# A change to a kernel

A Trainium2 kernel in raw Bass. Each change is traced through the code before it is run; then its result is given, and at the end why.

## The inputs

From the reference program:

~~~python
D_MODEL = 2048
BATCH = 1
SEQ = 256
DEPTH = 1
CHUNK = 64
N_MIXERS = 3
HEAD_DIM = 64
ROPE_THETA = 10000.0
MAX_START_FRAME = 4096
RMS_EPS = 1e-6
SUBLN_EPS = 1e-5
MASK_VALUE = -1e30
SWA_WINDOW = 128
SWA_WINDOW_CHUNKS = SWA_WINDOW // CHUNK
SWA_Q_HEADS = D_MODEL // HEAD_DIM
SWA_KV_HEADS = 8
SWA_GROUP = SWA_Q_HEADS // SWA_KV_HEADS
DIFF_HEADS = D_MODEL // (2 * HEAD_DIM)
DIFF_Q_BLOCK = 128
RWKV_HEAD = 64
RWKV_HEADS = D_MODEL // RWKV_HEAD
RWKV_DECAY_LORA = 96
RWKV_AAA_LORA = 96
RWKV_GATE_LORA = 256
RWKV_LNX_EPS = 64e-5
FFN_HIDDEN = ((8 * D_MODEL // 3 + 255) // 256) * 256
N_SWA_LAYERS = (DEPTH + N_MIXERS - 1) // N_MIXERS
N_DIFF_LAYERS = (DEPTH + N_MIXERS - 2) // N_MIXERS
N_RWKV_LAYERS = DEPTH // N_MIXERS
kernel_name = "hybrid_swa_diff_rwkv7_adaln_sandwich"
~~~

The reference program's inputs, by name, type and shape:

~~~text
x: float32 [1, 256, 2048]
c: float32 [1, 2048]
positions: int32 [1, 256]
mod_w: float32 [1, 2048, 12288]
mod_b: float32 [1, 12288]
norm_g: float32 [1, 4, 2048]
ffn_w_in: float32 [1, 2048, 11264]
ffn_w_out: float32 [1, 5632, 2048]
swa_w_qkv: float32 [1, 2048, 3072]
swa_w_o: float32 [1, 2048, 2048]
swa_sinks: float32 [1, 32]
diff_w_qkv: float32 [0, 2048, 6144]
diff_w_o: float32 [0, 2048, 2048]
diff_lambda: float32 [0, 4, 64]
diff_subln_g: float32 [0, 128]
rwkv_mu: float32 [0, 6, 2048]
rwkv_w_rkv: float32 [0, 3, 2048, 2048]
rwkv_w_o: float32 [0, 2048, 2048]
rwkv_w0: float32 [0, 2048]
rwkv_w1: float32 [0, 2048, 96]
rwkv_w2: float32 [0, 96, 2048]
rwkv_a0: float32 [0, 2048]
rwkv_a1: float32 [0, 2048, 96]
rwkv_a2: float32 [0, 96, 2048]
rwkv_g1: float32 [0, 2048, 256]
rwkv_g2: float32 [0, 256, 2048]
rwkv_k_k: float32 [0, 2048]
rwkv_k_a: float32 [0, 2048]
rwkv_r_k: float32 [0, 32, 64]
rwkv_lnx_g: float32 [0, 2048]
rwkv_lnx_b: float32 [0, 2048]
~~~

## The kernel

This version passes the check below. Parts that the changes do not touch are left out, as marked.

~~~python
from contextlib import ExitStack
import concourse.bass as bass
from concourse import mybir
P = 128
F32 = mybir.dt.float32
F32R = mybir.dt.float32r
I32 = mybir.dt.int32
ACT = mybir.ActivationFunctionType
ALU = mybir.AluOpType
AX = mybir.AxisListType
D = 2048
T = 256
HB = T // P
KT = D // P
N = 512
NB = D // N
HD = 64
HALF = HD // 2
CHUNK = 64
QH = D // HD
KVH = 8
KVW = KVH * HD
F = 5632
FB = F // N
FT = F // P
SCALE = float(HD) ** -0.5
RMS_EPS = 1e-6
MASKED = -1e30
WP = 4
WRING = 4
SRING = 2
MP = 2
MPN = KT // MP
MRING = 4
G_KV, G_Q0, G_ATT, G_WO, G_F1 = 0, 8, 12, 28, 40
G_F2 = G_F1 + 2 * WP * FB
SH_M, SC_M, GT_M, SH_F, SC_F, GT_F = (NB * n for n in range(6))
PI_IN = 3.1415925
TWO_PI = (6.28125, 0.0019350051879882812, 3.0199188e-07)
ROUND = 12582912.0
def after(q, s, n=1):
    return q + (s + n) // 4, (s + n) % 4
def build(nc, x, cT, pos, invf, mod_w, modbT, gT, w_qkv, w_o, sinks, w_in, w_out, out):
    with ExitStack() as ctx:
        def sb(name, shape, dt=F32):
            return ctx.enter_context(nc.sbuf_tensor(name, shape, dt))
        def sem(name):
            return ctx.enter_context(nc.semaphore(name))
# ... lines 49 to 55 left out
        ident = sb("ident", [P, P])
        ones = sb("ones", [P, P])
        ccol = sb("ccol", [P, KT])
        gcol = sb("gcol", [P, 4, KT])
        mbias = sb("mbias", [P, 6 * KT])
        modT = sb("modT", [P, 6 * KT])
        acol = sb("acol", [P, KT])
        vcol = sb("vcol", [P, KT])
# ... lines 64 to 68 left out
        ssq = sb("ssq", [P, HB, NB])
# ... lines 70 to 79 left out
        ctx.enter_context(nc.sbuf_tensor("arena", [P, 80 * 256], F32))
        def at(name, kb, shape, dt=F32):
            return nc.alloc_sbuf_tensor_at(name, shape, dt, offset=base + int(kb * 1024))
# ... lines 83 to 101 left out
        grow = at("grow", 64, [P, D])
        diag1 = at("diag1", 72, [P, 8, P])
        junk = at("junk", 76, [P, N])
# ... lines 105 to 109 left out
        ps = ctx.enter_context(nc.psum_tensor("ps", [P, 8, N], F32))
# ... lines 111 to 115 left out
        joined, reduced, mod_added = sem("joined"), sem("reduced"), sem("mod_added")
# ... lines 117 to 135 left out
        vc, diag_done, diag_pe, grow_done = sem("vc"), sem("diag_done"), sem("diag_pe"), sem("grow_done")
        ysq, ychain, yms, yrs, z_done = sem("ysq"), sem("ychain"), sem("yms"), sem("yrs"), sem("z_done")
        x1_done, x1sq, n2_act, n2_dve, n2_pe = (sem(n) for n in ("x1_done", "x1sq", "n2_act", "n2_dve", "n2_pe"))
        hf2, hhi2, h2_ready, h2p_ready, a2 = (sem(n) for n in ("hf2", "hhi2", "h2_ready", "h2p_ready", "a2"))
# ... lines 140 to 148 left out
            def load_w(q, s, src, first=False):
                if not first:
                    for done in (hi_done, lo_done, lop_done):
                        sp.wait_ge(done, 4 * q + s - 3)
                sp.dma_start(raw[:, s], src).then_inc(w_loaded[s], 16)
            def load_m(n, j, col=None, first=False):
                if not first:
                    sp.wait_ge(acc_step, MP * (MPN * n + j - 3))
                c = n if col is None else col
                src = mod_w.rearrange("(j t p) n -> j p t n", p=P, t=MP)[j][:, :, bass.ds(c * N, N)]
                sp.dma_start(mraw[:, j % 4], src).then_inc(m_loaded[j % 4], 16)
            def block_src(w, r, col):
                return w.rearrange("(r t p) n -> r p t n", p=P, t=WP)[r][:, :, bass.ds(col, N)]
            sp.dma_start(ccol[:, :], cT).then_inc(c_in, 16)
            def load_first_w(g):
                load_w(g // 4, g % 4, block_src(w_qkv, g // 3, (D, D + KVW, 0)[g % 3]), first=g < 4)
# ... lines 165 to 210 left out
            def f1_ahead(i, with_mod):
                for u in range(2):
                    for s in range(4):
                        col = F + i * N if u == 0 else (i + 1) * N
                        load_w(11 + 2 * i + u, s, block_src(w_in, s, col))
                        if with_mod:
                            for j in F_MOD[4 * u + s]:
                                load_m(GT_F - 1 + i, j)
# ... lines 219 to 236 left out
        def _(act):
            A = nc.scalar.activation
            def hi(q, s):
                act.wait_ge(w_loaded[s], 16 * (q + 1))
                if not (isinstance(q, int) and 4 * q + s < SRING):
                    act.wait_ge(pe_done, 4 * q + s - 1)
                A(whi[:, s % 2], raw[:, s], ACT.Copy).then_inc(hi_done, 1)
# ... lines 244 to 264 left out
            def half_ready(sig, count, q, b):
                if b == 0:
                    act.wait_ge(sig, count)
                else:
                    act.wait_ge(pe_done, 4 * q + 4)
# ... lines 270 to 294 left out
            def normalise(i):
                act.wait_ge(r_ready, 2 * i + 2)
                for h in range(4):
                    s = s1[:, 1, h, CHUNK:]
                    p = A(s, s, ACT.Copy, scale=den[:, 1, 1, h:h + 1])
                p.then_inc(p_act, 1)
            def pT_out(i):
                for u in range(2):
                    for part in range(3):
                        act.wait_ge(pt_pe, 6 * i + 3 * u + part + 1)
                        A(pT[:, u, part].rearrange("p h t -> p (h t)"), ps[:, 3 + 2 * u + part if part else 2 + u],
                          ACT.Copy).then_inc(pt_act, 1)
            def oT_out(i):
                for u in range(2):
                    act.wait_ge(pv_pe, 2 * i + u + 1)
                    A(oThi[:, bass.ds(4 * i + 2 * u, 2)].rearrange("p a t -> p (a t)"), ps[:, 6 + u],
                      ACT.Copy).then_inc(oThi_done, 1)
            def attention(i, first, last):
                q = 3 + i
                hi(*after(q, 0))
                if not first:
                    normalise(i - 1)
                hi(*after(q, 1))
                if not first:
                    act.wait_ge(rope_c, i + 2)
                    pT_out(i - 1)
                hi(*after(q, 2))
                for e in range(2):
                    act.wait_ge(qk_pe, 3 * i + e + 1)
                    A(qT[:, 2 * e:2 * e + 2].rearrange("p a t -> p (a t)"), ps[:, 2 + e],
                      ACT.Copy).then_inc(qT_done, 1)
                act.wait_ge(qk_pe, 3 * i + 3)
                A(kT[:].rearrange("p u t -> p (u t)"), ps[:, 4], ACT.Copy).then_inc(kT_done, 1)
                if not first:
                    oT_out(i - 1)
                hi(*after(q, 3))
                probs(i, 0)
                if last:
                    probs(i, 1)
                    return
                def evac_q(b):
                    half_ready(half_done, i + 4, q, b)
                    A(qs[:, b], ps[:, b], ACT.Copy).then_inc(half_evac, 1)
                act.wait_ge(rope_c, i + 2)
                evac_q(0)
                probs(i, 1, between=lambda: evac_q(1))
            def evac_y(w):
                for b in range(HB):
                    half_ready(half_done, 7 + w, 6 + w, b)
                    yb = y[:, b, bass.ds(w * N, N)]
                    A(yb, ps[:, b], ACT.Copy).then_inc(half_evac, 1)
                    act.wait_ge(half_evac, 12 + 2 * w + b + 1)
                    if not (isinstance(w, int) and w == b == 0):
                        act.wait_ge(ysq, 2 * w + b)
                    A(junk[:, :], yb, ACT.Square, accum_out=ssq[:, b, bass.ds(w, 1)]).then_inc(ysq, 1)
            attention(0, True, False)
            with act.Fori(1, 3) as i:
                attention(i, False, False)
            attention(3, False, True)
            normalise(3)
            pT_out(3)
            oT_out(3)
            evac_y(0)
            def grow_evac(rnd, b0, n0):
                for e in range(2):
                    act.wait_ge(diag_pe, n0 + 2 * rnd + e + 1)
                    A(grow[:, (2 * rnd + e) * N:(2 * rnd + e + 1) * N], ps[:, b0 + e],
                      ACT.Copy).then_inc(grow_done, 1)
            with act.Fori(1, 3) as w:
                for s in range(4):
                    hi(*after(6 + w, s))
                evac_y(w)
            hi(9, 1)
            grow_evac(0, 2, 0)
            hi(9, 2)
            grow_evac(1, 2, 0)
            hi(9, 3)
            def squares_y3(b):
                half_ready(half_done, 10, 9, b)
                act.wait_ge(ysq, 6 + b)
                A(junk[:, :], ps[:, b], ACT.Square, accum_out=ssq[:, b, 3:4]).then_inc(ysq, 1)
            def squares_x1(b):
                for e in range(4):
                    cs = slice(e * N, (e + 1) * N)
                    act.wait_ge(x1_done, 4 * b + e + 1)
                    A(y[:, b, cs], x1[:, b, cs], ACT.Square, accum_out=ssq[:, b, e:e + 1]).then_inc(x1sq, 1)
            def h2_hi(*steps):
                for n in steps:
                    b, r = H2_STEPS[n]
                    act.wait_ge(hf2, n + 1)
                    A(hThi[:, 4 * r:4 * r + 4, b * P:(b + 1) * P],
                      hf[:, n % 2].rearrange("p (k t) -> p k t", t=P), ACT.Copy).then_inc(hhi2, 1)
            squares_y3(0)
            squares_x1(0)
            hi(10, 0)
            squares_y3(1)
            hi(10, 1)
            h2_hi(0, 1)
            squares_x1(1)
            act.wait_ge(yrs, 4)
            A(y[:, 1, 0:D // 2], x1[:, 1, 0:D // 2], ACT.Copy, scale=rstd[:, 3:4]).then_inc(n2_act, 1)
            h2_hi(2, 3, 4, 5, 6, 7)
            def f1(i, first, tail):
                q = 10 + 2 * i
                for u in range(2):
                    for s in range(4):
                        if tail and u == 1 and s == 3:
                            gk(0, 0)
                        if not (first and u == s == 0):
                            hi(*after(q + u, s))
                        if u == 0 and s == 1 and not first:
                            act.wait_ge(gu_pe, 2 * i - 1)
                            A(guT[:, bass.ds(4 * i - 4, 4), 0:P],
                              ps[:, 6].rearrange("p (k t) -> p k t", t=P), ACT.Copy).then_inc(guT_done, 1)
                        if u == 0 and s == 3:
                            if not first:
                                act.wait_ge(gu_done, 2 * i)
                            for b in range(HB):
                                half_ready(f_half, 2 * i + 1, q, b)
                                A(sg[:, b], ps[:, b], ACT.Silu).then_inc(silu_done, 1)
                        if tail and u == 1 and s in (0, 2):
                            grow_evac(s // 2, 4, 4)
            def gk(i, s):
                act.wait_ge(pe_done, G_F2 + 4 * i + s - 3)
                if isinstance(i, int) and i == 0 and s == 0:
                    act.wait_ge(guT_done, 2 * (FB - 1))
                A(hThi[:, s], guT[:, bass.ds(4 * i + s, 1)].rearrange("p k t -> p (k t)"),
                  ACT.Copy).then_inc(gk_hi, 1)
# ... lines 423 to 430 left out
            def f2(i, end=False):
                for s in range(4):
                    if s < 3:
                        gk(i, s + 1)
                        hi(*after(q2 + i, s))
                    elif not end:
                        gk(i + 1, 0)
                        hi(*after(q2 + i, s))
# ... lines 439 to 443 left out
            for b in range(HB):
                act.wait_ge(y2_half, b + 1)
                A(guT[:, 8 * b:8 * b + 8].rearrange("p k t -> p (k t)"),
                  ps[:, 4 * b:4 * b + 4].rearrange("p a n -> p (a n)"), ACT.Square,
                  accum_out=stat[:, 2 + b:3 + b]).then_inc(y2sq, 1)
        @block.vector
        def _(dve):
            V = nc.vector
            def lo(q, s):
                dve.wait_ge(hi_done, 4 * q + s + 1)
                V.tensor_tensor(wlo[:, s % 2, 0:2], raw[:, s, 0:2], whi[:, s % 2, 0:2].bitcast(F32),
                                ALU.subtract).then_inc(lo_done, 1)
            def mod(n, j, a, waits):
                dve.wait_ge(m_loaded[j % 4], 16 * (2 * n + j // 4 + 1))
                if j == 0 and waits is not None:
                    dve.wait_ge(reduced, waits)
                for t in range(MP):
                    k = MP * j + t
                    c = ccol[:, k:k + 1]
                    if k < 2:
                        ins = V.tensor_scalar(acc[:, a, t], mraw[:, j % 4, t], c, None, ALU.mult)
                    else:
                        dve.wait_ge(acc_step, KT * n + k - 1)
                        ins = V.scalar_tensor_tensor(acc[:, a, t], mraw[:, j % 4, t], c, acc[:, a, t],
                                                     ALU.mult, ALU.add)
                    ins.then_inc(acc_step, 1)
            def mod_add(n, bank=MCOL):
                dve.wait_ge(reduced, n + 1)
                V.tensor_tensor(modT[:, bass.ds(4 * n, 4)], ps[:, bank, 0:4], mbias[:, bass.ds(4 * n, 4)],
                                ALU.add).then_inc(mod_added, 1)
            count = [0]
            def link(ins):
                count[0] += 1
                ins.then_inc(setup, 1)
                dve.wait_ge(setup, count[0])
# ... lines 479 to 504 left out
            def first_mod(n, js):
                for j in js:
                    mod(n, j, n % 2, n - 1 if n >= 2 else None)
# ... lines 508 to 522 left out
            def h_lo(c):
                dve.wait_ge(hhi_done, c + 1)
                V.tensor_tensor(hTlo[:, 4 * c:4 * c + 4], nT[:, 4 * c:4 * c + 4],
                                hThi[:, 4 * c:4 * c + 4].bitcast(F32), ALU.subtract).then_inc(h_ready, 1)
            def rope_parts(n, half_count, dst):
                dve.wait_ge(half_evac, half_count)
                V.tensor_tensor(dst.rearrange("p b (h d) -> p b h d", d=HD),
                                qs[:].rearrange("p b (h d) -> p b h d", d=HD),
                                ropeC[:].unsqueeze(2).broadcast_to([P, HB, 8, HD]), ALU.mult).then_inc(rope_a, 1)
                yield
                dve.wait_ge(rope_a, n + 1)
                dve.wait_ge(rope_b, 2 * n + 2)
                V.tensor_tensor(dst, dst, rtmp[:], ALU.add).then_inc(rope_c, 1)
                yield
# ... lines 537 to 570 left out
            def max_and_sinks(i):
                def second(u):
                    V.tensor_tensor(s1[:, u, :, CHUNK:].rearrange("p (e m) k -> p e m k", e=2),
                                    ps[:, 4 + 2 * u:6 + 2 * u, 0:6 * CHUNK].rearrange("p e (m k) -> p e m k", m=2),
                                    mask[:].unsqueeze(1).unsqueeze(1).broadcast_to([P, 2, 2, 3 * CHUNK]),
                                    ALU.add).then_inc(sc_read, 1)
                def first_half(u):
                    V.tensor_tensor(s0[:, u].rearrange("p (e m) k -> p e m k", e=2),
                                    ps[:, 2:4, u * 256:(u + 1) * 256].rearrange("p e (m k) -> p e m k", m=2),
                                    mask[:, CHUNK:].unsqueeze(1).unsqueeze(1).broadcast_to([P, 2, 2, P]),
                                    ALU.add).then_inc(sc_read, 1)
# ... lines 582 to 587 left out
                for u in range(2):
# ... lines 589 to 597 left out
                    V.tensor_tensor(esink[:, u].rearrange("p b h -> p (b h)"),
                                    negm[:, u].rearrange("p b h -> p (b h)"),
                                    sinkp[:, bass.ds(16 * i + 8 * u, 8)], ALU.add).then_inc(es_sum, 1)
            def denominator(i, u):
                dve.wait_ge(p_exp, 2 * i + u + 1)
                dve.wait_ge(es_done, 2 * i + u + 1)
                V.tensor_tensor(den[:, u], den[:, u], esink[:, u], ALU.add).then_inc(den_sum, 1)
                dve.wait_ge(den_sum, 2 * i + u + 1)
                V.reciprocal(den[:, u], den[:, u]).then_inc(r_ready, 1)
            def oT_lo(i):
                for u in range(2):
                    dve.wait_ge(oThi_done, 2 * i + u + 1)
                    V.tensor_tensor(oTlo[:, bass.ds(4 * i + 2 * u, 2)].rearrange("p a t -> p (a t)"), ps[:, 6 + u],
                                    oThi[:, bass.ds(4 * i + 2 * u, 2)].rearrange("p a t -> p (a t)").bitcast(F32),
                                    ALU.subtract).then_inc(oT_ready, 1)
            def attention(i, first, last):
                q = 3 + i
                m1, m2 = 9 + 2 * i, 10 + 2 * i
                def m(which, *js):
                    for j in js:
                        n = m1 - 1 + which
                        mod(n, j, which % 2, n - 1)
                turned = rope_parts(1 + i, 2 * (3 + i), qr[:])
                next(turned)
                if not first:
                    denominator(i - 1, 1)
                lo(*after(q, 0))
                mod_add(8 + 2 * i, MCOL0 if first else MCOL2)
                next(turned)
                m(1, 0, 1, 2, 3, 4)
                lo(*after(q, 1))
                m(1, 5, 6, 7)
                lo(*after(q, 2))
                m(2, 0)
                if not first:
                    oT_lo(i - 1)
                mod_add(m1)
                m(2, 1, 2, 3)
                max_and_sinks(i)
                lo(*after(q, 3))
                m(2, 4)
                denominator(i, 0)
                m(2, 5)
                if last:
                    denominator(i, 1)
                m(2, 6, 7)
            attention(0, True, False)
            with dve.Fori(1, 3) as i:
                attention(i, False, False)
            attention(3, False, True)
            for j in range(4):
                mod(17, j, 1, 16)
            oT_lo(3)
            mod_add(16)
            for j in range(4, 8):
                mod(17, j, 1, 16)
            V.tensor_tensor(vcol[:, :], modT[:, 2 * KT:3 * KT], gcol[:, 1], ALU.mult).then_inc(vc, 1)
            with dve.Fori(1, 3) as w:
                for s, js in enumerate(((0, 1), (2, 3, 4), (5, 6, 7), ())):
                    lo(*after(6 + w, s))
                    if s == 0:
                        mod_add(16 + w)
                    for j in js:
                        mod(17 + w, j, 0, 17 + w)
            mod_add(19)
            dve.wait_ge(mod_added, 20)
            V.scalar_tensor_tensor(acol[:, :], modT[:, 4 * KT:5 * KT], 1.0, gcol[:, 2], ALU.add,
                                   ALU.mult).then_inc(a2, 1)
            def gate(cols, count):
                dve.wait_ge(grow_done, count)
                V.tensor_tensor(y[:, :, cols], y[:, :, cols],
                                grow[:, cols].unsqueeze(1).broadcast_to([P, HB, cols.stop - cols.start]),
                                ALU.mult).then_inc(z_done, 1)
            def z_last(b):
                dve.wait_ge(ysq, 7 + b)
                V.tensor_tensor(y[:, b, 3 * N:], ps[:, b], grow[:, 3 * N:], ALU.mult).then_inc(z_done, 1)
            def norm_y(b):
                dve.wait_ge(ysq, 7 + b)
                V.tensor_scalar(stat[:, 6 + b:7 + b], ssq[:, b, 3:4], 1.0 / D, stat[:, 4 + b:5 + b], ALU.mult,
                                ALU.add).then_inc(yms, 1)
            def residual(b):
                dve.wait_ge(z_done, 3 + b)
                dve.wait_ge(yrs, 2 * b + 1)
                for e in range(4):
                    cs = slice(e * N, (e + 1) * N)
                    V.scalar_tensor_tensor(x1[:, b, cs], y[:, b, cs], rstd[:, b:b + 1], x1[:, b, cs], ALU.mult,
                                           ALU.add).then_inc(x1_done, 1)
                dve.wait_ge(x1sq, 4 * b + 4)
                V.tensor_reduce(stat[:, b:b + 1], ssq[:, b], AX.X, ALU.add).then_inc(ychain, 1)
                dve.wait_ge(ychain, 3 + b)
                V.tensor_scalar(stat[:, 8 + b:9 + b], stat[:, b:b + 1], 1.0 / D, RMS_EPS, ALU.mult,
                                ALU.add).then_inc(yms, 1)
            def norm_x1(b, e):
                dve.wait_ge(yrs, 2 * b + 2)
                cs = slice(e * D // 2, (e + 1) * D // 2)
                V.tensor_scalar(y[:, b, cs], x1[:, b, cs], rstd[:, 2 + b:3 + b], None, ALU.mult).then_inc(n2_dve, 1)
            def h2_mod(*steps):
                for n in steps:
                    b, r = H2_STEPS[n]
                    dve.wait_ge(n2_pe, 4 * b + r + 1)
                    if n >= 2:
                        dve.wait_ge(h2p_ready if n % 2 else h2_ready, n // 2)
                    for t in range(4):
                        k = 4 * r + t
                        ins = V.tensor_scalar(hf[:, n % 2, t * P:(t + 1) * P],
                                              ps[:, H2_BANKS[4 * b + r], t * P:(t + 1) * P],
                                              acol[:, k:k + 1], modT[:, 3 * KT + k:3 * KT + k + 1],
                                              ALU.mult, ALU.add)
                    ins.then_inc(hf2, 1)
            def h2_lo(n):
                b, r = H2_STEPS[n]
                dve.wait_ge(hhi2, n + 1)
                V.tensor_tensor(hTlo[:, 4 * r:4 * r + 4, b * P:(b + 1) * P],
                                hf[:, n % 2].rearrange("p (k t) -> p k t", t=P),
                                hThi[:, 4 * r:4 * r + 4, b * P:(b + 1) * P].bitcast(F32),
                                ALU.subtract).then_inc(h2_ready, 1)
            lo(9, 1)
            dve.wait_ge(half_evac, 16)
            dve.wait_ge(ysq, 4)
            gate(slice(0, 2 * N), 2)
            lo(9, 2)
            dve.wait_ge(ysq, 6)
            gate(slice(2 * N, 3 * N), 4)
            V.tensor_reduce(stat[:, 12:14], ssq[:, :, 0:3], AX.X, ALU.add).then_inc(ychain, 1)
            dve.wait_ge(ychain, 1)
            V.tensor_scalar(stat[:, 4:6], stat[:, 12:14], 1.0 / D, RMS_EPS, ALU.mult, ALU.add).then_inc(ychain, 1)
            dve.wait_ge(ychain, 2)
            lo(9, 3)
            dve.wait_ge(x1_in, 32)
            dve.wait_ge(a2, 1)
            norm_y(0)
            z_last(0)
            residual(0)
            norm_x1(0, 0)
            norm_x1(0, 1)
            lo(10, 0)
            norm_y(1)
            z_last(1)
            h2_mod(0)
            h2_mod(1)
            h2_lo(0)
            lo(10, 1)
            residual(1)
            norm_x1(1, 1)
            h2_mod(2, 3)
            h2_lo(2)
            h2_mod(4, 5)
            h2_lo(4)
            h2_mod(6, 7)
            h2_lo(6)
            def f1(i, first, with_mod, tail):
                q = 10 + 2 * i
                for u in range(2):
                    for s in range(4):
                        if tail and u == 1 and s == 3:
                            gk_low(0, 0)
                        if not (first and u == s == 0):
                            lo(*after(q + u, s))
                        if u == 0 and s == 1 and not first:
                            dve.wait_ge(gu_pe, 2 * i)
                            V.tensor_copy(guT[:, bass.ds(4 * i - 4, 4), P:2 * P],
                                          ps[:, 7].rearrange("p (k t) -> p k t", t=P)).then_inc(guT_done, 1)
                        if with_mod:
                            for j in F_MOD[4 * u + s]:
                                mod(GT_F - 1 + i, j, 0, GT_F - 1 + i)
                if with_mod:
                    mod_add(GT_F - 1 + i)
                for b in range(HB):
                    if b == 0:
                        dve.wait_ge(f_half, 2 * i + 2)
                    else:
                        dve.wait_ge(pe_done, 4 * (q + 1) + 4)
                    dve.wait_ge(silu_done, 2 * i + b + 1)
                    V.tensor_tensor(gu[:, b], sg[:, b], ps[:, 2 + b], ALU.mult).then_inc(gu_done, 1)
            def gk_low(i, s):
                dve.wait_ge(gk_hi, 4 * i + s + 1)
                V.tensor_tensor(hTlo[:, s], guT[:, bass.ds(4 * i + s, 1)].rearrange("p k t -> p (k t)"),
                                hThi[:, s].bitcast(F32), ALU.subtract).then_inc(gk_lo, 1)
            f1(0, True, False, False)
            with dve.Fori(1, 5) as i:
                f1(i, False, True, False)
            dve.wait_ge(mod_added, 24)
            dve.wait_ge(diag_done, 2)
            V.tensor_tensor(vcol[:, :], modT[:, 5 * KT:6 * KT], gcol[:, 3], ALU.mult).then_inc(vc, 1)
            with dve.Fori(5, FB - 1) as i:
                f1(i, False, False, False)
# ... lines 784 to 788 left out
            def f2(i, end=False):
                for s in range(4):
                    if s < 3:
                        gk_low(i, s + 1)
                        lo(*after(q2 + i, s))
                    elif not end:
                        gk_low(i + 1, 0)
                        lo(*after(q2 + i, s))
# ... lines 797 to 800 left out
            for b in range(HB):
                dve.wait_ge(y2sq, b + 1)
                V.tensor_scalar(stat[:, 10 + b:11 + b], stat[:, 2 + b:3 + b], 1.0 / D, RMS_EPS, ALU.mult,
                                ALU.add).then_inc(y2ms, 1)
                dve.wait_ge(y2rs, b + 1)
                for e in range(4):
# ... lines 807 to 817 left out
        def _(pool):
            G = nc.gpsimd
            def lo(q, s):
                pool.wait_ge(hi_done, 4 * q + s + 1)
                G.tensor_tensor(wlo[:, s % 2, 2:4], raw[:, s, 2:4], whi[:, s % 2, 2:4].bitcast(F32),
                                ALU.subtract).then_inc(lop_done, 1)
            def inv_root(dst, src, done):
                G.tensor_tensor(dst, src, mhalf[:, :], ALU.pow).then_inc(done, 1)
# ... lines 826 to 833 left out
            def join(n, a):
                pool.wait_ge(acc_step, KT * (n + 1))
                G.tensor_tensor(acc[:, a, 0], acc[:, a, 0], acc[:, a, 1], ALU.add).then_inc(joined, 1)
            def rope(n, half_count):
                pool.wait_ge(half_evac, half_count)
                x4 = qs[:].rearrange("p b (h d) -> p b h d", d=HD)
                t4 = rtmp[:].rearrange("p b (h d) -> p b h d", d=HD)
                for a, b in ((0, HALF), (HALF, 0)):
                    G.tensor_tensor(t4[:, :, :, a:a + HALF], x4[:, :, :, b:b + HALF],
                                    ropeS[:, :, a:a + HALF].unsqueeze(2).broadcast_to([P, HB, 8, HALF]),
                                    ALU.mult).then_inc(rope_b, 1)
            for c in range(4):
# ... lines 846 to 851 left out
                join(2 * c + 1, 1)
            pool.wait_ge(tables, 1)
            for g in (9, 10, 11):
                lo(g // 4, g % 4)
# ... lines 856 to 858 left out
            def normalise(i, u):
                pool.wait_ge(r_ready, 2 * i + u + 1)
                G.tensor_tensor(s0[:, u], s0[:, u], den[:, u, 0].unsqueeze(2).broadcast_to([P, 4, P]),
                                ALU.mult).then_inc(p_pool, 1)
                if u == 0:
                    p = s1[:, u, :, CHUNK:]
                    G.tensor_tensor(p, p, den[:, u, 1].unsqueeze(2).broadcast_to([P, 4, 3 * CHUNK]),
                                    ALU.mult).then_inc(p_pool, 1)
            def attention(i, first, last):
                q = 3 + i
                rope(1 + i, 2 * (3 + i))
                if not first:
                    normalise(i - 1, 1)
                lo(*after(q, 0))
                lo(*after(q, 1))
                if first:
                    pool.wait_ge(rope_c, 1)
                else:
                    pool.wait_ge(qk_pe, 3 * i)
                for twin in range(2):
                    G.tensor_copy(kst[:, :, :, twin], kr[:, :, bass.ds(2 * i * HD, 2 * HD)]
                                  .rearrange("p b (h d) -> p b h d", d=HD)).then_inc(k_staged, 1)
                join(9 + 2 * i, 1)
                lo(*after(q, 2))
                if first:
                    pool.wait_ge(half_evac, 4)
                else:
                    pool.wait_ge(pv_pe, 2 * i)
                G.tensor_copy(vst[:], vr[:, :, bass.ds(2 * i * HD, 2 * HD)]
                              .rearrange("p b (h d) -> p b h d", d=HD)).then_inc(v_staged, 1)
                lo(*after(q, 3))
                normalise(i, 0)
                if last:
                    normalise(i, 1)
                join(10 + 2 * i, 0)
            attention(0, True, False)
            with pool.Fori(1, 3) as i:
                attention(i, False, False)
            attention(3, False, True)
            join(17, 1)
            def diagonals(dst, rnd):
                for k in range(8):
                    ins = G.tensor_scalar(dst[:, k], ident[:, :], vcol[:, 8 * rnd + k:8 * rnd + k + 1], None,
                                          ALU.mult)
                ins.then_inc(diag_done, 1)
            with pool.Fori(1, 3) as w:
                for s in range(4):
                    lo(*after(6 + w, s))
                    if s == 2:
                        join(17 + w, 0)
            pool.wait_ge(vc, 1)
            diagonals(diag1, 0)
            for s in range(2):
                lo(*after(9, s))
            pool.wait_ge(diag_pe, 2)
            diagonals(diag1, 1)
            lo(9, 3)
            def rstds(n):
                pool.wait_ge(yms, n + 1)
                dst, src = n % 2 * 2 + n // 2, 6 + n % 2 * 2 + n // 2
                inv_root(rstd[:, dst:dst + 1], stat[:, src:src + 1], yrs)
            def h2_lo(n):
                b, r = H2_STEPS[n]
                pool.wait_ge(hhi2, n + 1)
                G.tensor_tensor(hTlo[:, 4 * r:4 * r + 4, b * P:(b + 1) * P],
                                hf[:, n % 2].rearrange("p (k t) -> p k t", t=P),
                                hThi[:, 4 * r:4 * r + 4, b * P:(b + 1) * P].bitcast(F32),
                                ALU.subtract).then_inc(h2p_ready, 1)
            rstds(0)
            rstds(1)
            lo(10, 0)
            rstds(2)
            lo(10, 1)
            h2_lo(1)
            rstds(3)
            for n in (3, 5, 7):
                h2_lo(n)
            def f1(i, first, with_mod):
                for u in range(2):
                    for s in range(4):
                        if not (first and u == s == 0):
                            lo(*after(10 + 2 * i + u, s))
                        if with_mod and (u, s) == (1, 1):
                            join(GT_F - 1 + i, 0)
            f1(0, True, False)
            with pool.Fori(1, 5) as i:
                f1(i, False, True)
            with pool.Fori(5, FB - 1) as i:
                f1(i, False, False)
            for s in range(4):
                lo(*after(10 + 2 * (FB - 1), s))
            pool.wait_ge(vc, 2)
            diagonals(diag3, 0)
            for s in range(2):
                lo(*after(11 + 2 * (FB - 1), s))
            pool.wait_ge(diag_pe, 6)
            diagonals(diag3, 1)
            for s in range(2, 4):
# ... lines 957 to 963 left out
            for b in range(HB):
                pool.wait_ge(y2ms, b + 1)
                inv_root(rstd[:, 4 + b:5 + b], stat[:, 10 + b:11 + b], y2rs)
        @block.tensor
        def _(pe):
            mm = nc.tensor.matmul
            def split_ready(q, s):
                for done in (hi_done, lo_done, lop_done):
                    pe.wait_ge(done, 4 * q + s + 1)
            def three(dst, hi, lo, s, n, start, stop):
                mm(dst, hi, whi[:, s % 2, n], start=start, stop=False)
                mm(dst, hi, wlo[:, s % 2, n], start=False, stop=False)
                return mm(dst, lo, whi[:, s % 2, n], start=False, stop=stop)
            def project(q, s, hT, lT, bank, half_sig, bank_free=None, slot=None, halves=(0, 1)):
                r = s if slot is None else slot
                split_ready(q, r)
                for b in halves:
                    if s == 0 and bank_free is not None:
                        pe.wait_ge(bank_free[0], bank_free[1] + b)
                    for t in range(WP):
                        k = WP * s + t
                        last = three(ps[:, bank + b], hT[:, k, b * P:(b + 1) * P], lT[:, k, b * P:(b + 1) * P],
                                     r, t, k == 0, k == KT - 1)
                    if s == 3 and b == 0:
                        last.then_inc(half_sig, 1)
                if 1 in halves:
                    last.then_inc(pe_done, 1)
            def turn(dst, src):
                return nc.tensor.transpose(dst, src, ident[:, :])
            def reduce(n, a, bank=MCOL, col=0):
                pe.wait_ge(joined, n + 1)
                if not (col or isinstance(n, int) and n == 0):
                    pe.wait_ge(mod_added, n)
                for f in range(4):
                    last = mm(ps[:, bank, col + f:col + f + 1], acc[:, a, 0, f * P:(f + 1) * P], ones[:, 0:1],
                              start=True, stop=True)
                last.then_inc(reduced, 1)
# ... lines 1001 to 1017 left out
            def p_turned(i, added):
                for u in range(2):
                    pe.wait_ge(p_pool, 3 * i + 2 * u + 1)
                    for h in range(4):
                        t = turn(ps[:, 2 + u, h * P:(h + 1) * P], s0[:, u, h])
                    t.then_inc(pt_pe, 1)
                    if u == 0:
                        pe.wait_ge(p_pool, 3 * i + 2)
                    else:
                        pe.wait_ge(p_act, i + 1)
                    for part in range(2):
                        if u == part == 1:
                            pe.wait_ge(mod_added, added)
                        for h in range(4):
                            t = turn(ps[:, 4 + 2 * u + part, h * P:(h + 1) * P],
                                     s1[:, u, h, part * P:(part + 1) * P])
                        t.then_inc(pt_pe, 1)
            def outputs(i):
                pe.wait_ge(pt_act, 6 * i + 6)
                pe.wait_ge(v_staged, i + 1)
                for u in range(2):
                    for e in range(2):
                        o = ps[e * HD:(e + 1) * HD, 6 + u].rearrange("p (m b t) -> p m b t", m=2, b=HB)
                        heads = slice(2 * e, 2 * e + 2)
                        mm(o[:, :, 0], vst[:, 0, u], pT[:, u, 0, heads], start=True, stop=True)
                        mm(o[:, :, 1], vst[:, 0, u], pT[:, u, 1, heads], start=True, stop=False)
                        t = mm(o[:, :, 1], vst[:, 1, u], pT[:, u, 2, heads], start=False, stop=True)
                    t.then_inc(pv_pe, 1)
            def attention(i, first, last):
                q = 3 + i
                hT, lT = (oThi, oTlo) if last else (hThi, hTlo)
                def piece(s, halves=(0, 1)):
                    if last:
                        pe.wait_ge(oT_ready, 2 * s + 2)
                    project(q, s, hT, lT, 0, half_done, (half_evac, 2 * (3 + i) - 1), halves=halves)
                piece(0)
                if not first:
                    pe.wait_ge(sc_read, 4 * i)
                    reduce(8 + 2 * i, 0, MCOL2)
                    p_turned(i - 1, 9 + 2 * i)
                piece(1)
                pe.wait_ge(rope_c, 2 + i)
                if not first:
                    pe.wait_ge(pt_act, 6 * i)
                for pr in range(4):
                    for b in range(HB):
                        t = turn(ps[:, 2 + pr // 2, ((pr % 2) * 2 + b) * P:((pr % 2) * 2 + b + 1) * P],
                                 qr[:, b, pr * P:(pr + 1) * P])
                    if pr % 2:
                        t.then_inc(qk_pe, 1)
                pe.wait_ge(k_staged, 2 * i + 2)
                for u in range(2):
                    for b in range(HB):
                        t = turn(ps[:, 4, (2 * u + b) * P:(2 * u + b + 1) * P],
                                 kst[:, b, u].rearrange("p c d -> p (c d)"))
                t.then_inc(qk_pe, 1)
                if not first:
                    outputs(i - 1)
                piece(2, (0,))
                reduce(9 + 2 * i, 1)
                pe.wait_ge(qT_done, 2 * i + 2)
                pe.wait_ge(kT_done, i + 1)
                for u in range(2):
                    if not first:
                        pe.wait_ge(oT_ready, 2 * (i - 1) + u + 1)
                    for e in range(2):
                        rows = slice(e * HD, (e + 1) * HD)
                        if u == 0 and e == 1:
                            pe.wait_ge(mod_added, 10 + 2 * i)
                        for m in range(2):
                            pr = 2 * u + m
                            mm(ps[:, 2 + e, (2 * u + m) * P:(2 * u + m + 1) * P], qT[rows, pr, 0:P],
                               kT[rows, u, 0:P], start=True, stop=True)
                            t = mm(ps[:, 4 + 2 * u + e, m * 192:(m + 1) * 192], qT[rows, pr, P:2 * P],
                                   kT[rows, u, CHUNK:], start=True, stop=True)
                    t.then_inc(sc_pe, 1)
                piece(2, (1,))
                if last:
                    pe.wait_ge(sc_read, 4 * i + 4)
                    p_turned(i, 10 + 2 * i)
                    outputs(i)
                    reduce(10 + 2 * i, 0)
                piece(3)
            attention(0, True, False)
            with pe.Fori(1, 3) as i:
                attention(i, False, False)
            attention(3, False, True)
            reduce(17, 1)
            def spread(src, rnd, bank, n0):
                pe.wait_ge(diag_done, n0 // 2 + rnd + 1)
                for e in range(2):
                    for k in range(4):
                        t = mm(ps[:, bank + e, k * P:(k + 1) * P], ones[:, :], src[:, 4 * e + k],
                               start=True, stop=True)
                    t.then_inc(diag_pe, 1)
            with pe.Fori(1, 3) as w:
                for s in range(4):
                    project(6 + w, s, oThi, oTlo, 0, half_done, (half_evac, 2 * (6 + w) - 1))
                reduce(17 + w, 0)
            def project9(s, halves=(0, 1)):
                project(9, s, oThi, oTlo, 0, half_done, (half_evac, 17), halves=halves)
            project9(0)
            spread(diag1, 0, 2, 0)
            project9(1)
            pe.wait_ge(grow_done, 2)
            spread(diag1, 1, 2, 0)
            for b in range(HB):
                for s in (2, 3):
                    project9(s, (b,))
            def norm_turn(b):
                for r in range(4):
                    if b == 0:
                        pe.wait_ge(n2_dve, r // 2 + 1)
                    elif r // 2:
                        pe.wait_ge(n2_dve, 3)
# ... lines 1133 to 1135 left out
                    if bank == 2:
                        pe.wait_ge(grow_done, 4)
                    if b == 1 and bank in H2_BANKS[0:4]:
                        pe.wait_ge(hf2, H2_STEPS.index((0, H2_BANKS.index(bank))) + 1)
                    if b == 0 and bank == MCOL:
                        pe.wait_ge(mod_added, 20)
                    for t in range(4):
                        k = 4 * r + t
                        last = turn(ps[:, bank, t * P:(t + 1) * P], y[:, b, k * P:(k + 1) * P])
                    last.then_inc(n2_pe, 1)
            norm_turn(0)
            def gu_turn(i):
                for b in range(HB):
                    pe.wait_ge(gu_done, 2 * (i - 1) + b + 1)
                    for t in range(4):
                        last = turn(ps[:, 6 + b, t * P:(t + 1) * P], gu[:, b, t * P:(t + 1) * P])
                    last.then_inc(gu_pe, 1)
            def f1(i, first, with_mod, tail):
                q = 10 + 2 * i
                if first:
                    for pair in ((0, 1), (2, 3)):
                        for b in range(HB):
                            if b == 1 and pair == (0, 1):
                                norm_turn(1)
                            for s in pair:
                                n = H2_STEPS.index((b, s))
                                pe.wait_ge(h2p_ready if n % 2 else h2_ready, n // 2 + 1)
                                project(q, s, hThi, hTlo, 0, f_half, halves=(b,))
                else:
                    for s in range(4):
                        project(q, s, hThi, hTlo, 0, f_half, (silu_done, 2 * i - 1))
                        if s == 1:
                            gu_turn(i)
                for s in range(4):
                    project(q + 1, s, hThi, hTlo, 2, f_half, None if first else (gu_done, 2 * i - 1))
                    if with_mod and s == 2:
                        reduce(GT_F - 1 + i, 0)
                    if tail and s == 0:
                        spread(diag3, 0, 4, 4)
                    if tail and s == 2:
                        pe.wait_ge(grow_done, 6)
                        spread(diag3, 1, 4, 4)
# ... lines 1178 to 1210 left out
SETUP_ANGLES = 17
F_MOD = [(0, 1), (2,), (3,), (4, 5), (6,), (7,), (), ()]
H2_STEPS = [(0, 0), (0, 1), (1, 0), (1, 1), (0, 2), (0, 3), (1, 2), (1, 3)]
H2_BANKS = [4, 5, 6, 7, 2, 3, 4, 5]
def kernel(**inputs):
# ... lines 1216 to 1219 left out
    def cols(a):
        return np.ascontiguousarray(a.reshape(-1, P).T)
# ... lines 1222 to 1243 left out
    for name, a in arrays.items():
        feed[f"in_{name}"] = a
        args.append(nc.dram_tensor(f"in_{name}", a.shape, mb.dt.from_np(a.dtype), kind="ExternalInput").ap())
    args.append(nc.dram_tensor("out_0", (T, D), mb.dt.float32, kind="ExternalOutput").ap())
# ... lines 1248 to 1251 left out
~~~

## The check

Each version is built for the chip and then run in the instruction-level simulator with its race detector on. The run must end, and the outputs must be finite and agree with the reference within bounds. A version can fail by a data race, a semaphore race, a deadlock, NaN or inf, wrong values, a read of memory that it has not written, or a refusal by the build. The simulator fills memory that was never written with NaN and refuses most reads of bytes that still belong to an earlier tile. The race detector takes semaphore waits and drains, with what follows from them, as order. Queue order serves between TensorE's matmuls and transposes, except in the row-tile case below; on another engine it does not order a compute instruction's write after an earlier compute instruction's read, whatever the distance. It also counts as data races, when nothing orders them, two engines on one PSUM bank and 32-partition quadrant, reads included; two matmuls from different row tiles of one tiling mode into one bank and quadrant; and two Pool instructions in which different Q7 cores both read or both write the same 16 partitions, the cores being counted from each operand's start partition. A wait on an engine's compute instruction covers its earlier compute instructions. Most reads of SBUF or PSUM bytes last written under another tensor's name are refused, padding included.

## Change 1, to the kernel above

~~~diff
--- before.py
+++ after.py
@@ -358,21 +358,19 @@
             def grow_evac(rnd, b0, n0):
                 for e in range(2):
                     act.wait_ge(diag_pe, n0 + 2 * rnd + e + 1)
-                    A(grow[:, (2 * rnd + e) * N:(2 * rnd + e + 1) * N], ps[:, b0 + e],
+                    A(grow[:, bass.ds((2 * rnd + e) * N, N)], ps[:, b0 + e],
                       ACT.Copy).then_inc(grow_done, 1)
             with act.Fori(1, 3) as w:
                 for s in range(4):
                     hi(*after(6 + w, s))
+                    if s == 1:
+                        grow_evac(w - 1, 2, 0)
                 evac_y(w)
-            hi(9, 1)
-            grow_evac(0, 2, 0)
-            hi(9, 2)
-            grow_evac(1, 2, 0)
-            hi(9, 3)
+            for s in range(1, 4):
+                hi(9, s)
             def squares_y3(b):
                 half_ready(half_done, 10, 9, b)
-                act.wait_ge(ysq, 6 + b)
-                A(junk[:, :], ps[:, b], ACT.Square, accum_out=ssq[:, b, 3:4]).then_inc(ysq, 1)
+                A(y[:, b, 3 * N:], ps[:, b], ACT.Square, accum_out=ssq[:, b, 3:4]).then_inc(ysq, 1)
             def squares_x1(b):
                 for e in range(4):
                     cs = slice(e * N, (e + 1) * N)
@@ -393,14 +391,16 @@
             squares_x1(1)
             act.wait_ge(yrs, 4)
             A(y[:, 1, 0:D // 2], x1[:, 1, 0:D // 2], ACT.Copy, scale=rstd[:, 3:4]).then_inc(n2_act, 1)
-            h2_hi(2, 3, 4, 5, 6, 7)
+            h2_hi(2, 3, 4, 5)
+            hi(10, 2)
+            h2_hi(6, 7)
             def f1(i, first, tail):
                 q = 10 + 2 * i
                 for u in range(2):
                     for s in range(4):
                         if tail and u == 1 and s == 3:
                             gk(0, 0)
-                        if not (first and u == s == 0):
+                        if not (first and u == 0 and s < 2):
                             hi(*after(q + u, s))
                         if u == 0 and s == 1 and not first:
                             act.wait_ge(gu_pe, 2 * i - 1)
@@ -645,24 +645,20 @@
             with dve.Fori(1, 3) as i:
                 attention(i, False, False)
             attention(3, False, True)
+            V.tensor_tensor(vcol[:, :], modT[:, 2 * KT:3 * KT], gcol[:, 1], ALU.mult).then_inc(vc, 1)
             for j in range(4):
                 mod(17, j, 1, 16)
             oT_lo(3)
             mod_add(16)
             for j in range(4, 8):
                 mod(17, j, 1, 16)
-            V.tensor_tensor(vcol[:, :], modT[:, 2 * KT:3 * KT], gcol[:, 1], ALU.mult).then_inc(vc, 1)
             with dve.Fori(1, 3) as w:
-                for s, js in enumerate(((0, 1), (2, 3, 4), (5, 6, 7), ())):
+                for s, js in enumerate(((0, 1, 2), (3, 4), (5, 6), (7,))):
                     lo(*after(6 + w, s))
                     if s == 0:
                         mod_add(16 + w)
                     for j in js:
-                        mod(17 + w, j, 0, 17 + w)
-            mod_add(19)
-            dve.wait_ge(mod_added, 20)
-            V.scalar_tensor_tensor(acol[:, :], modT[:, 4 * KT:5 * KT], 1.0, gcol[:, 2], ALU.add,
-                                   ALU.mult).then_inc(a2, 1)
+                        mod(17 + w, j, 1, 17 + w)
             def gate(cols, count):
                 dve.wait_ge(grow_done, count)
                 V.tensor_tensor(y[:, :, cols], y[:, :, cols],
@@ -682,6 +678,8 @@
                     cs = slice(e * N, (e + 1) * N)
                     V.scalar_tensor_tensor(x1[:, b, cs], y[:, b, cs], rstd[:, b:b + 1], x1[:, b, cs], ALU.mult,
                                            ALU.add).then_inc(x1_done, 1)
+                if b == 1:
+                    lo(10, 1)
                 dve.wait_ge(x1sq, 4 * b + 4)
                 V.tensor_reduce(stat[:, b:b + 1], ssq[:, b], AX.X, ALU.add).then_inc(ychain, 1)
                 dve.wait_ge(ychain, 3 + b)
@@ -714,7 +712,7 @@
             lo(9, 1)
             dve.wait_ge(half_evac, 16)
             dve.wait_ge(ysq, 4)
-            gate(slice(0, 2 * N), 2)
+            gate(slice(0, 2 * N), 4)
             lo(9, 2)
             dve.wait_ge(ysq, 6)
             gate(slice(2 * N, 3 * N), 4)
@@ -723,6 +721,10 @@
             V.tensor_scalar(stat[:, 4:6], stat[:, 12:14], 1.0 / D, RMS_EPS, ALU.mult, ALU.add).then_inc(ychain, 1)
             dve.wait_ge(ychain, 2)
             lo(9, 3)
+            mod_add(19)
+            dve.wait_ge(mod_added, 20)
+            V.scalar_tensor_tensor(acol[:, :], modT[:, 4 * KT:5 * KT], 1.0, gcol[:, 2], ALU.add,
+                                   ALU.mult).then_inc(a2, 1)
             dve.wait_ge(x1_in, 32)
             dve.wait_ge(a2, 1)
             norm_y(0)
@@ -730,20 +732,21 @@
             residual(0)
             norm_x1(0, 0)
             norm_x1(0, 1)
+            h2_mod(0)
             lo(10, 0)
             norm_y(1)
+            h2_lo(0)
+            h2_mod(1)
             z_last(1)
-            h2_mod(0)
-            h2_mod(1)
-            h2_lo(0)
-            lo(10, 1)
             residual(1)
             norm_x1(1, 1)
             h2_mod(2, 3)
             h2_lo(2)
             h2_mod(4, 5)
             h2_lo(4)
-            h2_mod(6, 7)
+            h2_mod(6)
+            lo(10, 2)
+            h2_mod(7)
             h2_lo(6)
             def f1(i, first, with_mod, tail):
                 q = 10 + 2 * i
@@ -751,7 +754,7 @@
                     for s in range(4):
                         if tail and u == 1 and s == 3:
                             gk_low(0, 0)
-                        if not (first and u == s == 0):
+                        if not (first and u == 0 and s < 2):
                             lo(*after(q + u, s))
                         if u == 0 and s == 1 and not first:
                             dve.wait_ge(gu_pe, 2 * i)
@@ -897,22 +900,18 @@
             attention(3, False, True)
             join(17, 1)
             def diagonals(dst, rnd):
-                for k in range(8):
-                    ins = G.tensor_scalar(dst[:, k], ident[:, :], vcol[:, 8 * rnd + k:8 * rnd + k + 1], None,
-                                          ALU.mult)
-                ins.then_inc(diag_done, 1)
+                G.tensor_tensor(dst[:], ident[:].unsqueeze(1).broadcast_to([P, 8, P]),
+                                vcol[:, bass.ds(8 * rnd, 8)].unsqueeze(2).broadcast_to([P, 8, P]),
+                                ALU.mult).then_inc(diag_done, 1)
+            pool.wait_ge(vc, 1)
             with pool.Fori(1, 3) as w:
-                for s in range(4):
+                lo(*after(6 + w, 0))
+                diagonals(diag1, w - 1)
+                for s in range(1, 4):
                     lo(*after(6 + w, s))
-                    if s == 2:
-                        join(17 + w, 0)
-            pool.wait_ge(vc, 1)
-            diagonals(diag1, 0)
-            for s in range(2):
-                lo(*after(9, s))
-            pool.wait_ge(diag_pe, 2)
-            diagonals(diag1, 1)
-            lo(9, 3)
+                join(17 + w, 1)
+            for s in range(1, 4):
+                lo(9, s)
             def rstds(n):
                 pool.wait_ge(yms, n + 1)
                 dst, src = n % 2 * 2 + n // 2, 6 + n % 2 * 2 + n // 2
@@ -931,12 +930,14 @@
             lo(10, 1)
             h2_lo(1)
             rstds(3)
-            for n in (3, 5, 7):
-                h2_lo(n)
+            h2_lo(3)
+            h2_lo(5)
+            lo(10, 2)
+            h2_lo(7)
             def f1(i, first, with_mod):
                 for u in range(2):
                     for s in range(4):
-                        if not (first and u == s == 0):
+                        if not (first and u == 0 and s < 2):
                             lo(*after(10 + 2 * i + u, s))
                         if with_mod and (u, s) == (1, 1):
                             join(GT_F - 1 + i, 0)
@@ -1073,7 +1074,8 @@
                 t.then_inc(qk_pe, 1)
                 if not first:
                     outputs(i - 1)
-                piece(2, (0,))
+                if not last:
+                    piece(2, (0,))
                 reduce(9 + 2 * i, 1)
                 pe.wait_ge(qT_done, 2 * i + 2)
                 pe.wait_ge(kT_done, i + 1)
@@ -1091,7 +1093,7 @@
                             t = mm(ps[:, 4 + 2 * u + e, m * 192:(m + 1) * 192], qT[rows, pr, P:2 * P],
                                    kT[rows, u, CHUNK:], start=True, stop=True)
                     t.then_inc(sc_pe, 1)
-                piece(2, (1,))
+                piece(2, (0, 1) if last else (1,))
                 if last:
                     pe.wait_ge(sc_read, 4 * i + 4)
                     p_turned(i, 10 + 2 * i)
@@ -1102,7 +1104,6 @@
             with pe.Fori(1, 3) as i:
                 attention(i, False, False)
             attention(3, False, True)
-            reduce(17, 1)
             def spread(src, rnd, bank, n0):
                 pe.wait_ge(diag_done, n0 // 2 + rnd + 1)
                 for e in range(2):
@@ -1113,14 +1114,15 @@
             with pe.Fori(1, 3) as w:
                 for s in range(4):
                     project(6 + w, s, oThi, oTlo, 0, half_done, (half_evac, 2 * (6 + w) - 1))
-                reduce(17 + w, 0)
+                    if s == 0:
+                        reduce(16 + w, 1)
+                    if s == 1:
+                        spread(diag1, w - 1, 2, 0)
             def project9(s, halves=(0, 1)):
                 project(9, s, oThi, oTlo, 0, half_done, (half_evac, 17), halves=halves)
             project9(0)
-            spread(diag1, 0, 2, 0)
             project9(1)
-            pe.wait_ge(grow_done, 2)
-            spread(diag1, 1, 2, 0)
+            reduce(19, 1)
             for b in range(HB):
                 for s in (2, 3):
                     project9(s, (b,))
~~~

### Trace

**Step 1. Hunks.**
- ACT: `grow_evac` takes a register offset and moves into `Fori(1,3)` at s==1 (`diag_pe`, `grow_done`, banks 2/3).
- ACT: `squares_y3` writes `y[:, b, 3N:]`, not `junk`, and its `ysq` wait goes.
- ACT: `hi(10,2)` moves between `h2_hi(5)` and `h2_hi(6)`; f1's skip widens.
- DVE: `vcol` comes earlier; mods are regrouped; mods 18 and 19 use `acc` slot 1; `mod_add(19)` and `acol` follow `lo(9,3)`; `lo(10,1)` sits inside `residual(1)`; the first gate waits for 4; the h2 steps are reordered, with `lo(10,2)` among them.
- Pool: `diagonals` is one broadcast `tensor_tensor`, now in the loop; joins 18 and 19 use slot 1; `lo(10,2)` moves.
- PE: last attention's piece 2 is whole; `reduce(17)` and `reduce(18)` follow s==0, `spread` follows s==1, `reduce(19)` follows `project9(1)`; `wait_ge(grow_done, 2)` is removed.

**Step 2. Whole piece 2 in the last attention.** ACT issues `hi(7,0)` before `probs(3,0)`, and it waits `pe_done` 27, which is piece (6,2). Can the scores ahead of that piece need something behind `hi(7,0)`? They need `qT_done` 8, `kT_done` 4, `oT_ready` 6 and `mod_added` 16. ACT's evacuations and `oT_out(2)` precede `hi(7,0)`. DVE's `oT_lo(2)` and `mod_add(15)` precede `lo(7,0)`. `reduce(15)` now runs sooner. No cycle.

**Step 3. The accumulator slot.** `mod(18,0,1,18)` overwrites `acc[1]`, which held 17. It waits `reduced` 18, which is `reduce(17,1)`, and that waited `joined` 18. At w=2, `mod(19,0)` waits 19, meaning `reduce(18,1)`. Joins and reduces all name slot 1. Then `mod(20,...,0,20)` goes back to slot 0, last used by 16. Values and order agree.

**Step 4. Does the loop hang?**
- w=1: PE `project(7,0)` needs `half_evac` 13 from `evac_y(0)`. `reduce(17)` needs `joined` 18, issued before Pool's loop, and `mod_added` 17. DVE does `lo(7,1)`, then `mod_add(17)` on `reduced` 18.
- Pool does `lo(7,1)` and then `diagonals`, so `project(7,1)` has its split. `spread` waits `diag_done` 1. ACT has done `hi(7,2)` (needing `pe_done` 29) and waits `diag_pe` 1 and 2. `hi(7,3)` follows.
- w=1 end: Pool's `join(18)` waits `acc_step` 304. DVE reaches it after `lo(8,0)`, whose `hi(8,0)` needs `pe_done` 31 from `project(7,2)`.
- w=2: `reduce(18)` wants `joined` 19 and `mod_added` 18, both supplied by w=1. `spread` wants `diag_done` 2.
- `reduce(19)` wants `joined` 20 and `mod_added` 19, both supplied by w=2.

**Step 5. SP loads.** Mod j=2 is now consumed after `lo(7,1)` rather than `lo(7,2)`, and j=7 after `lo(8,0)`. The SP lines for this loop are left out. If weight (7+w,s) precedes that stage's mods, as in `f1_ahead`, then load (8,1) needs only split (7,1), which is done before mod 2. The printed ring waits show no cycle; the exact SP order stays unseen.

**Step 6. `diag1`, `grow` and banks 2/3 after the lost wait.**
- Could `spread` 1 overwrite banks 2/3 before `grow_evac(0)` reads them? PE first ran `project(8,1)`, which waits `hi_done` 34. `hi(8,1)` is behind `grow_evac(0)` on ACT, and a wait covers the earlier instructions.
- Could Pool rewrite `diag1` under `spread` 0? Pool's `lo(8,1)` also waits `hi_done` 34, and ACT had waited `diag_pe` 2.
- The first `spread` follows `outputs(3)`, which waited `pt_act` 24, so ACT has finished with banks 2/3.
- Arena bytes 64–76 KiB may hold attention buffers, and their map is left out. Pool's first diagonal follows `vc` 1 (DVE through attention 3) and `hi_done` 30, whose ACT side passed `pv_pe` 8 and `pe_done` 28. ACT's `grow` write inherits all this through `diag_pe`. Attention readers are ordered.

**Step 7. Operands.** `diagonals` computes ident[p,j] times vcol[p,8·rnd+k], the same diagonal as before. All operands are in SBUF with start partition 0, so each Q7 core keeps its own partitions. `vcol` uses modT columns 32–47, blocks 8–11. DVE had waited `reduced` 16, and PE's `reduce(15)` had waited `mod_added` 15, which orders that same-engine read. The Trainium skill warns that program order alone would not on VectorE; here the semaphore chain exists. The second `vcol` write still waits `diag_done` 2.

**Step 8. `squares_y3` and the gates.** ACT writes `y[:, b, 1536:]`. `z_last(b)` overwrites it after `ysq` 7+b, and the gates stop at column 1536. `ssq` column 3 is disjoint from `evac_y`'s columns, and `junk` is no longer touched, so the dropped wait protects nothing. `squares_x1` rewrites `y` after `x1_done`, which orders it behind DVE. The first gate's `grow_done` 4 is reached in w=2, before `evac_y(2)`.

**Step 9. `mod_add(19)` late.** `lo(9,3)` needs `hi(9,3)` on `pe_done` 38, from `project9(1)`; `reduce(19)` follows it. `norm_turn(0)` retains `mod_added` 20 for MCOL, and DVE waits `a2` before `h2_mod` reads `acol`.

**Step 10. Reordered h2 start.**
- `h2_mod(0)` needs `n2_pe` 1, from `n2_dve` 1 already issued. `lo(10,0)` needs `hi(10,0)` on `pe_done` 39. `norm_y(1)` needs `ysq` 8, issued after `hi(10,0)`.
- `h2_lo(0)` needs `hhi2` 1: ACT runs `hi(10,1)` on `pe_done` 40, then `h2_hi(0)`. `h2_hi(1)` needs the `h2_mod(1)` that follows.
- `residual(1)` needs `yrs` 3: Pool's `rstds(2)` precedes its `lo(10,1)`. `x1sq` 8 follows `h2_hi(1)`. `rstds(3)` needs `yms` 4, after `h2_lo(1)`.
- Is bank 1 overwritten before `z_last(1)` reads it? `project(10,0,(1,))` waits `h2_ready` 2, `h2_lo(2)`, which comes after `z_last(1)`. Bank 0 is behind `h2_ready` 1, after `z_last(0)`.

**Step 11. `hi(10,2)` before `h2_hi(6)`.** It needs `pe_done` 41, so (10,0) half 1, hence `norm_turn(1)` and `h2_ready` 2. That turn's banks 4 and 5 need `hf2` 1 and 2, and `h2_lo(2)`, behind `h2_mod(2, 3)`, needs no step past 3. Nothing there needs step 6. DVE's `h2_mod(6)` has `h2_ready` 3 and `n2_pe` 7. Pool issues `h2_lo(5)` before `lo(10,2)`, so `h2_mod(7)` gets `h2p_ready` 3. Split slot 0 is free by `pe_done` 41. The skip `s < 2` drops exactly (10,1) and (10,2) on all three engines, so the counts stay aligned.

**Step 12. Weighing.** No printed line yields a fault. The riskiest new access is `spread` 1 into banks 2/3 without its `grow_done` wait, closed by `project(8,1)` waiting `hi_done` 34. What remains open is the unseen SP order and arena map. The forecast is a pass.

Verdict before the run: it passes the check (chance of passing: 86 in 100).

### Result

The version passed the check.

## Why change 1 passed

A near version failed with a data race:

~~~text
RaceCondition: Single-core race (core 0)
WRITE(hf_71) without proper synchronization with prior op WRITE(junk_70) which is Activation instruction #233, but this WRITE is only synchronized with Activation instructions through #231.
Prior Instruction I-1661 : ACT Activation wait:S[ysq]>=7 out=[dt.float32@junk_70_set:[[512, 128], [1, 512]], dt.float32@ssq_set+7:[[8, 128], [1, 1]]] in=[dt.float32@ps_set+512:[[4096, 128], [1, 512]], 0, 1, 0] func=ActivationFunctionType.Square  update:S[ysq]++1
[cut]
~~~

From that version to this one:

~~~diff
--- before.py
+++ after.py
@@ -371,6 +371,5 @@
             def squares_y3(b):
                 half_ready(half_done, 10, 9, b)
-                act.wait_ge(ysq, 6 + b)
-                A(junk[:, :], ps[:, b], ACT.Square, accum_out=ssq[:, b, 3:4]).then_inc(ysq, 1)
+                A(y[:, b, 3 * N:], ps[:, b], ACT.Square, accum_out=ssq[:, b, 3:4]).then_inc(ysq, 1)
             def squares_x1(b):
                 for e in range(4):
~~~

The place that could most easily break is DVE's early `h2_mod(0)`, which writes `hf`. The message shows `hf` over bytes last written as `junk`; the printed `at` lines give no address for `hf`.

In the near version, `squares_y3(1)` still wrote `junk`. The named ACT instruction fits it exactly: it waits `ysq` 7, reads `ps_set+512` (bank 1) and writes `ssq_set+7`. DVE was ordered only through ACT #231, and the write is #233. The `hf` writer is likely `h2_mod(0)`: it now stands before `norm_y(1)`, whose `dve.wait_ge(ysq, 7 + b)` asks for 8. Before the change, `norm_y(1)` and `z_last(1)` came first, and that wait covered the write.

The passing version writes `A(y[:, b, 3 * N:], ps[:, b], ...)` instead. The last `junk` writes are then those of `evac_y(2)`, ending at `ysq` 6, and DVE has waited for 6 before its second gate. The new `y` columns are safe: gates stop at column 1536, `z_last(b)` waits `ysq` 7+b, and `squares_x1(b)` waits `x1_done`, behind `z_done` 3+b. The dropped ACT wait had ordered successive `junk` writes, which no longer occur there.

The rule is the check's: two writes to the same bytes need an order.

On a chip. No chip run of this version is shown, and a pass in the simulator leaves that open.

The trace in hindsight. The forecast was right. Step 8 came nearest: it found the new `y` destination and its order before `z_last`. It missed why the move matters. Step 10 tested the early `h2_mod(0)` for hangs and PSUM banks, never for the bytes of `hf`, and step 12 called `spread` the riskiest access.

Step 8 is false in "`junk` is no longer touched": `evac_y` still writes it, six times in all, and only `squares_y3` stopped. The conclusion about the dropped wait still stands.

The recounted values agree: `pe_done` 27, 29, 31, 38 to 41, `hi_done` 30 and 34, `acc_step` 304. Step 5 rested on the left-out SP order and step 6 on the left-out arena map; the pass settles both for the simulator only.

To carry over. When a write into a reused arena is moved ahead of a semaphore wait, list which reads and last writes under the older names that wait covered, and check that each is either gone or still covered by an earlier wait or an explicit drain.
